# A change to a kernel

A Trainium2 kernel in raw Bass. Each change is traced through the code before it is run; then its result is given, and at the end why.

## The inputs

From the reference program:

~~~python
D_MODEL = 1024
BATCH = 1
SEQ = 512
DEPTH = 2
DEC_BATCH = 1
DEC_SEQ = 32
PAST_LEN = 256
CHUNK = 64
N_META = 16
A_HEADS = 8
A_NOPE = 64
A_ROPE = 32
A_V = 64
A_LORA = 256
ROPE_THETA = 10000.0
B_QHEADS = 8
B_KVHEADS = 2
B_G = B_QHEADS // B_KVHEADS
B_HD = 64
B_WINDOW = 128
B_WCHUNKS = B_WINDOW // CHUNK
C_HEADS = 4
C_DK = 128
C_DV = 256
C_LOWRANK = 16
C_TAU = 16.0
C_BLOCK = 16
D_FF = 4 * D_MODEL
N_BRANCH = 3
Q_BLOCK = 128
EPS = 1e-6
NEG = -1e30
SPLITS = (A_HEADS * A_NOPE, A_HEADS * A_ROPE, A_LORA, A_ROPE,
          B_QHEADS * B_HD, B_KVHEADS * B_HD, B_KVHEADS * B_HD,
          C_HEADS * C_DK, C_HEADS * C_DK, C_HEADS * C_DV, C_LOWRANK, C_HEADS * C_DV,
          N_BRANCH * D_MODEL)
D_IN = sum(SPLITS)
kernel_name = 'hybrid_mla_swa_gla_stream_step'
_drawn_inputs = setup_inputs
def setup_inputs(seed: int = 0) -> dict:
    key = jax.random.key(seed)
    ks = iter(jax.random.split(key, 32))
    def nrm(shape, scale=1.0):
        return scale * jax.random.normal(next(ks), shape, jnp.float32)
    def gain(shape):
        return 1.0 + 0.05 * jax.random.normal(next(ks), shape, jnp.float32)
    win = min(B_WINDOW, PAST_LEN)
    return {
        'x_prompt': nrm((BATCH, SEQ, D_MODEL)),
        'x_sample': nrm((DEC_BATCH, DEC_SEQ, D_MODEL)),
        'cache_A_ckv': nrm((DEPTH, DEC_BATCH, PAST_LEN, A_LORA)),
        'cache_A_krope': nrm((DEPTH, DEC_BATCH, PAST_LEN, A_ROPE)),
        'cache_A_meta_ckv': nrm((DEPTH, DEC_BATCH, N_META, A_LORA)),
        'cache_A_meta_krope': nrm((DEPTH, DEC_BATCH, N_META, A_ROPE)),
        'cache_B_k': nrm((DEPTH, DEC_BATCH, win, B_KVHEADS, B_HD)),
        'cache_B_v': nrm((DEPTH, DEC_BATCH, win, B_KVHEADS, B_HD)),
        'cache_B_meta_k': nrm((DEPTH, DEC_BATCH, N_META, B_KVHEADS, B_HD)),
        'cache_B_meta_v': nrm((DEPTH, DEC_BATCH, N_META, B_KVHEADS, B_HD)),
        'state_C': nrm((DEPTH, DEC_BATCH, C_HEADS, C_DK, C_DV), 0.5),
        'meta_tokens': nrm((N_META, D_MODEL)),
        'g_pre_mix': gain((DEPTH, D_MODEL)),
        'w_in': nrm((DEPTH, D_MODEL, D_IN), D_MODEL ** -0.5),
        'g_kv': gain((DEPTH, A_LORA)),
        'w_uk': nrm((DEPTH, A_LORA, A_HEADS, A_NOPE), A_LORA ** -0.5),
        'w_uv': nrm((DEPTH, A_LORA, A_HEADS, A_V), A_LORA ** -0.5),
        'b_sinks': nrm((DEPTH, B_QHEADS), 0.5),
        'w_alpha': nrm((DEPTH, C_LOWRANK, C_HEADS * C_DK), C_LOWRANK ** -0.5),
        'b_alpha': nrm((DEPTH, C_HEADS * C_DK), 0.1),
        'g_gla': gain((DEPTH, C_DV)),
        'w_up_a': nrm((DEPTH, A_HEADS * A_V, D_MODEL), (A_HEADS * A_V) ** -0.5),
        'w_up_b': nrm((DEPTH, B_QHEADS * B_HD, D_MODEL), (B_QHEADS * B_HD) ** -0.5),
        'w_up_c': nrm((DEPTH, C_HEADS * C_DV, D_MODEL), (C_HEADS * C_DV) ** -0.5),
        'w_out': nrm((DEPTH, D_MODEL, D_MODEL), D_MODEL ** -0.5),
        'g_post_mix': gain((DEPTH, D_MODEL)),
        'g_pre_mlp': gain((DEPTH, D_MODEL)),
        'w_ff1': nrm((DEPTH, D_MODEL, D_FF), D_MODEL ** -0.5),
        'w_ff2': nrm((DEPTH, D_FF, D_MODEL), D_FF ** -0.5),
        'g_post_mlp': gain((DEPTH, D_MODEL)),
    }
def setup_inputs(seed=0):
    import zlib
    import numpy as np
    out = dict(_drawn_inputs(seed))
    spreads = {}
    factors = {'b_sinks': 8.0}
    for name, (base, spread) in spreads.items():
        noise = np.random.default_rng([zlib.crc32(name.encode()), seed]).standard_normal(out[name].shape)
        drawn = base * np.exp(spread * noise) if base else spread * noise
        out[name] = jnp.asarray(drawn.astype(out[name].dtype))
    for name, factor in factors.items():
        out[name] = (out[name] * factor).astype(out[name].dtype)
    return out
~~~

## The kernel

This version passes the check below. Parts that the changes do not touch are left out, as marked.

~~~python
import concourse.bass as bass
from concourse import mybir
from contextlib import ExitStack
import numpy as np
F32 = mybir.dt.float32
F32R = mybir.dt.float32r
ALU = mybir.AluOpType
ACT = mybir.ActivationFunctionType
AX = mybir.AxisListType
P = 128
D = 1024
KD = D // P
SEQ, META, DEC = 512, 16, 32
T = SEQ + META + DEC
HALF = T // 2
DEPTH = 2
CHUNK = 64
# ... lines 18 to 25 left out
BLK = 16
# ... lines 27 to 29 left out
META0, SAMP0 = SEQ, SEQ + META
MIXED = META + DEC
# ... lines 32 to 38 left out
SUPER = [(META0, META)] + [(128 * i, 128) for i in range(SEQ // 128)] + [(SAMP0, DEC)]
# ... lines 40 to 72 left out
NCONST = _at
# ... lines 74 to 88 left out
    def done(self, engine, name=None):
        self.count[engine] += 1
        if name is not None:
            key = engine, self.layer, name
            assert key not in self.seen, key
            self.seen[key] = self.count[engine]
        return 1
    def mark(self, engine, name):
        self.seen[engine, self.layer, name] = self.count[engine]
    def at(self, engine, name, layer):
        if self.known is None:
            return 1
        return self.known[engine, layer, name]
def build(nc, io, known):
    st = Steps(known)
    ctx = ExitStack()
    with ctx:
        def sem(name):
            return ctx.enter_context(nc.semaphore(name))
        base = 16512
        place = {"next": base}
        def at(name, shape, dt, offset):
            size = 4 * int(np.prod(shape[1:]))
            assert offset + size <= 229344, (name, offset + size)
            return nc.alloc_sbuf_tensor_at(name, shape, dt, offset=offset)
# ... lines 114 to 148 left out
        const = at("const", [P, NCONST], F32, r_const)
        par = at("par", [P, DEPTH * NPARAM], F32, r_par)
        g_pre_mix = at("g_pre_mix", [P, DEPTH * KD], F32, r_gpre)
        def c_(name, rows=P):
            a, w = CONST[name]
            return const[0:rows, a:a + w]
# ... lines 155 to 159 left out
        def wt(name, shape, dt=F32, off=None):
            size = 4 * int(np.prod(shape[1:]))
            if off is None:
                off = wk["next"]
                wk["next"] += (size + 31) // 32 * 32
            return at(name, shape, dt, off), off
        kra, _ = wt("kra", [P, T])
        keep = wk["next"]
        state, _ = wt("state", [P, 8, C_DV])
        amat, _ = wt("amat", [P, T])
        ktok, _ = wt("ktok", [P, 6, 128])
        ebl = [wt(f"ebl{i}", [P, T])[0] for i in range(2)]
        cproj = [wt(f"cproj{i}", [P, 6, T])[0] for i in range(2)]
        kend, _ = wt("kend", [P, T])
        bcum = [wt(f"bcum{i}", [P, T])[0] for i in range(2)]
        zlog, _ = wt("zlog", [P, T])
# ... lines 176 to 181 stand in the diff
            at_ += n
        assert wk["next"] <= 229344, wk["next"]
        gsq = at("gsq", [P, 2, T], F32, r_x)
        oh = at("oh", [P, 2, T], F32, r_x + 2 * row)
        vtok = at("vtok", [P, 6, 256], F32, r_x + 4 * row)
        qe = at("qe", [P, T], F32, r_x + 4 * row + 6144)
        gsig = sig
        cksq = at("cksq", [P, 2, T], F32, r_oc + 14 * row)
        ckv_off = 229344 - 2 * row
        assert wk["next"] <= ckv_off
        ckv = at("ckv", [P, KL, T], F32, ckv_off)
        q_cat = at("q_cat", [P, A_HEADS, T], F32, keep)
        oa_raw = at("oa_raw", [P, 4, 2, T], F32, keep)[:, :, 0, :]
        oa_lo = at("oa_lo", [P, 4, 2, T], F32R, keep)[:, :, 0, :]
        oa_hi = at("oa_hi", [P, 4, 2, T], F32R, keep)[:, :, 1, :]
        wk["next"] = keep + 8 * row
        k_cat, k_off = wt("k_cat", [P, A_HEADS, KCOLS])
        qr = at("qr", [P, 2, T], F32, k_off + 6 * 4 * KCOLS)
        qcos = at("qcos", [P, T], F32, k_off + 4 * 4 * KCOLS)
        cct = at("cct", [P, KL, CKEYS], F32, r_x + 4 * row)
        va, _ = wt("va", [P, 4, 512])
        va_48, _ = wt("va_48", [P, 512])
        va_mix, va_cm = va_48[0:MIXED, :], va_48[64:64 + META, :]
        va_c, _ = wt("va_c", [P, 2, 512])
        p_off = wk["next"]
        prob = [wt(f"prob{i}", [P, 1056 + 2 * META * i])[0] for i in range(2)]
# ... lines 208 to 210 left out
        ptf, _ = wt("ptf", [P, 2, 512])
        pt_last, _ = wt("pt_last", [P, 2, 128])
# ... lines 213 to 216 left out
        stat, _ = wt("stat", [P, 2, 24])
# ... lines 218 to 227 left out
        v_own, _ = wt("v_own", [P, 4, 128])
        v_prev, _ = wt("v_prev", [80, 3, 128])
        v_mix, _ = wt("v_mix", [MIXED, 128])
        kb_c, _ = wt("kb_c", [P, WIN + META])
        vb_c, _ = wt("vb_c", [P, 128])
        vb_cm, _ = wt("vb_cm", [META, 128])
        ptf_b = [ptf, wt("ptf_second", [P, 2, 512])[0]]
        ptm_b, _ = wt("ptm_pair", [META, 2, 192])
        vb_keys, _ = wt("vb_keys", [P, 3, META + CHUNK])
        assert wk["next"] <= p_off, (wk["next"], p_off)
        dps = [ctx.enter_context(nc.psum_tensor(f"dense{i}", [P, 512], F32)) for i in range(2)]
        ps = ctx.enter_context(nc.psum_tensor("att", [P, 6, 512], F32))
        S0, S1, M_, T0, T1, O_ = range(6)
        PAIRS = [slice(0, 2), slice(3, 5)]
        pe_done, act_done, dve_done, pool_done = (sem(n) for n in ("pe_done", "act_done", "dve_done", "pool_done"))
        w_loaded = [sem(f"w_loaded{s}") for s in range(len(w_at))]
        par_loaded = sem("par_loaded")
        spilled = sem("x_spilled")
# ... lines 246 to 257 left out
        DENSE_BANKS = [dps[0][:, 0:HALF], dps[1][:, 0:HALF]] + [ps[:, b, 0:HALF] for b in (T0, T1, M_, O_)]
        TWO, THREE, SIX = range(2), (0, 1, 4), range(6)
        FOUR = (0, 1, 4, 5)
        OWN, PREV = (S0, T0), (S1, T1)
# ... lines 262 to 268 stand in the diff
            [(ckv, 256, 128, va[:, 2, :]), (ckv, 384, 128, va[:, 3, :])],
            [(cct, 0, 128, va_c[:, 0, :]), (cct, 128, 128, va_c[:, 1, :])],
            [(cct, PAST, META, va_cm[:, :]), (ckv, META0, MIXED, va_mix[:, :])],
# ... lines 272 to 275 left out
        PAIR_BANK = (S0, S1, T0)
        def level_of(m):
            a, n = LEVEL_AT[m]
            return level[:, a:a + n]
        def level_mask(m, rows, width):
            a = CONST["selrep"][0] + 64 * LEVELS.index(m)
            return const[0:rows, a:a + width].bitcast(mybir.dt.int32)
        def halves_of(m, ap):
            v = ap.rearrange("p (g c t) -> p g c t", c=2, t=m)
            return v[:, :, 0, :], v[:, :, 1, :]
        def spans_of(m):
            if m > 16:
                return [((0, SEQ), (0, SEQ))]
# ... lines 289 to 298 stand in the diff
            if s == 0:
                return "act"
            if s < 4:
                return "dve"
            return "act" if s % 2 == 0 else "dve"
        def program(block):
            H = (slice(0, HALF), slice(HALF, T))
            def A(e, n, layer=None):
                return st.at(e, n, st.layer if layer is None else layer)
# ... lines 308 to 622 left out
            def bank(u, o, hf):
# ... lines 624 to 652 left out
            def prob_view(j, i):
                nk = key_count("a", i)
                c0 = 2 * key_count("a", 0) if i == 4 else 0
# ... lines 656 to 664 left out
            def prob_mixed(j):
                c0 = 2 * key_count("a", 0)
# ... lines 667 to 742 left out
            def _(pe):
# ... lines 744 to 840 left out
                def gla(h, s):
                    pr = cproj[h % 2]
                    q, kk = pr[:, 0, :], pr[:, 1, :]
                    if s == "p z":
# ... lines 845 to 847 left out
                        else:
                            pe.wait_ge(dve_done, A("dve", f"gla amat {h - 1} 1"))
# ... lines 850 to 853 left out
                    if s == "p lev 0":
# ... lines 855 to 859 left out
                        for i, pair in enumerate(PAIR):
                            pe.wait_ge(dve_done, A("dve", f"gla lev {h} {i}"))
                            for n_, m in ((1, pair[1]), (0, pair[0])):
                                e = level_of(m)
                                rows = 64 if m == 64 else P
                                for sb in range(4):
                                    c0 = 256 * n_ + 64 * sb
                                    late = halves_of(m, e[:, 128 * sb:128 * sb + 128])[1]
                                    mm = pe.matmul(ps[0:rows, PAIR_BANK[i], c0:c0 + 64].rearrange("p (g t) -> p g t", t=m),
                                                   e[:, 128 * sb:128 * sb + rows], late, start=(n_ == 1 and sb == 0), stop=True,
                                                   skip_group_check=True)
                            mm.then_inc(pe_done, st.done("pe", f"gla lev {h} {i}"))
                    if s == "p lev 1":
                        pe.wait_ge(act_done, A("act", f"gla rstd {h - 1}" if h > 0 else "prep a 0"))
                        for sb in range(4):
                            c = slice(128 * sb, 128 * sb + 128)
                            mm = pe.matmul(ps[:, M_, c], kk[:, c], q[:, c], start=(sb == 0), stop=True, skip_group_check=True)
                        mm.then_inc(pe_done, st.done("pe", f"gla lev {h} 3"))
                        one = level_of(1)
                        pe.wait_ge(dve_done, A("dve", f"gla lev {h} 3"))
# ... lines 880 to 899 stand in the diff
                        pe.wait_ge(dve_done, A("dve", f"gla amat {h} 2"))
                        for i in range(4):
# ... lines 902 to 909 stand in the diff
                        pe.wait_ge(dve_done, A("dve", f"gla amat {h} 4"))
# ... lines 911 to 917 stand in the diff
                            mm.then_inc(pe_done, st.done("pe", f"gla vtok {h} {g}"))
                    if s == "p kv":
                        pe.wait_ge(act_done, A("act", f"gla vtok {h}"))
                        pe.wait_ge(act_done, A("act", f"gla ktok {h} 1"))
                        if h + 1 < C_HEADS:
                            pe.wait_ge(act_done, A("act", f"gla z {h + 1}"))
# ... lines 924 to 946 stand in the diff
                    if s == "p ms":
                        pe.wait_ge(dve_done, A("dve", f"gla sum {h}"))
                        for hf in range(2):
                            mm = pe.matmul(ps[:, (M_, O_)[hf], 0:HALF], c_("ones_v"), gsq[:, 0, H[hf]], start=True, stop=True)
                        mm.then_inc(pe_done, st.done("pe", f"gla ms {h}"))
                def prep_a(s):
                    if s in ("square", "load", "load cache"):
                        return
                    if s == 0:
                        pe.wait_ge(act_done, A("act", "ckv sq"))
                        for k in range(KL):
                            for hf in range(2):
                                mm = pe.matmul(ps[:, (M_, O_)[hf], 0:HALF], c_("ones_v"), cksq[:, k, H[hf]],
# ... lines 960 to 962 left out
                    pair = prep_pair(s).start
# ... lines 964 to 1033 left out
                def turn(br, j):
# ... lines 1035 to 1041 left out
                    if br == "a":
                        for a in range(2):
                            for kt in range(i + 1):
                                c0 = a * META + 128 * kt
# ... lines 1046 to 1055 left out
                def values(j):
# ... lines 1057 to 1072 left out
                    dst = ps[:, O_, 0:256]
                    if i == 0:
                        dst, mixed = ps[:, M_, 0:MIXED], slice(0, MIXED)
# ... lines 1076 to 1097 left out
                def b_scores(i):
# ... lines 1099 to 1105 left out
                    for g in range(B_G):
                        qc = slice(128 * i, 128 * i + 128) if i < 4 else slice(META0, T)
                        rows = P if i < 4 else MIXED
                        for n_ in range(2):
                            for t in range(2):
                                r64 = slice(64 * t, 64 * t + 64)
                                if i < 4:
                                    first = max(128 * i - CHUNK, 0)
                                    o, key = ((0, kb[r64, META0:SAMP0]), (META, kb[r64, first:128 * i + 128]))[n_]
                                    c0 = 208 * (g % 2) + o
                                else:
                                    o, key = ((0, kb_c[r64, :]), (WIN + META, kb[r64, META0:T]))[n_]
                                    c0 = 192 * (g % 2) + o
# ... lines 1119 to 1187 left out
            def _(act):
# ... lines 1189 to 1201 left out
                def link(ins, name=None):
                    ins.then_inc(act_done, st.done("act", name))
                    act.wait_ge(act_done, st.count["act"])
# ... lines 1205 to 1264 left out
                def square(u, hf, src):
# ... lines 1266 to 1269 left out
                    dst = nsum[:, 0, H[hf]] if n == 0 else nsum[:, 2, H[i % 2]]
# ... lines 1271 to 1279 left out
                def square_x(which, j, hf):
# ... lines 1281 to 1286 left out
                    dst = nsum[:, square_at(j), :].rearrange("p (a n) -> p a n", a=2)
                    act.activation(dst, x[:, 2 * j:2 * j + 2, H[hf]], ACT.Square).then_inc(act_done, st.done("act", f"sq {which} {j} {hf}"))
# ... lines 1289 to 1296 left out
                def spill():
# ... lines 1298 to 1303 left out
                    act.dma_start(io["x_spill"], x[:, :, :]).then_inc(spilled, 16)
                def gla(h, s):
# ... lines 1306 to 1320 left out
                    if s.startswith("v arg"):
                        i = int(s[-1])
                        act.wait_ge(pool_done, A("pool", f"gla arg {h} {i}"))
                        a, b = LEVEL_AT[PAIR[i][0]][0], sum(LEVEL_AT[PAIR[i][1]])
                        act.activation(level[:, a:b], level[:, a:b], ACT.Exp, scale=1.0 / 16).then_inc(act_done, st.done("act", f"gla arg {h} {i}"))
                        if i == 2:
# ... lines 1327 to 1330 left out
                            act.activation(level_of(1), odd, ACT.Exp, scale=1.0 / 16).then_inc(act_done, st.done("act", f"gla arg {h} 3"))
                    if s == "v end":
                        act.wait_ge(dve_done, A("dve", f"gla scan {h}"))
                        act.activation(ebl[h % 2][:, :], bcum[h % 2][:, :], ACT.Exp, scale=1.0 / 16).then_inc(act_done, st.done("act", f"gla eb {h}"))
                        act.wait_ge(pool_done, A("pool", f"gla kend {h}"))
                        act.activation(kend[:, :], kend[:, :], ACT.Exp, scale=1.0 / 16).then_inc(act_done, st.done("act", f"gla kend {h}"))
                    if s == "v vtok":
                        act.wait_ge(spilled, 16 * (l + 1))
                        if h > 0:
                            act.wait_ge(pe_done, A("pe", f"gla o {h - 1}"))
                        for g, pair in enumerate(VTOK_PAIRS):
                            act.wait_ge(pe_done, A("pe", f"gla vtok {h} {g}"))
                            if g < 2:
# ... lines 1344 to 1361 stand in the diff
                            act.wait_ge(dve_done, A("dve", f"gla out {h - 1} 1"))
                        link(act.activation(gsig[:, :, :], pr[:, 4:6, :], ACT.Abs))
                        link(act.activation(gsig[:, :, :], gsig[:, :, :], ACT.Exp, scale=-1.0))
# ... lines 1365 to 1367 left out
                    if s == "v o":
# ... lines 1369 to 1377 left out
                        act.activation(oh[:, :, 0:SEQ], ps[:, M_::3, :], ACT.Copy).then_inc(act_done, st.done("act"))
# ... lines 1379 to 1384 left out
                    if s == "v rstd":
# ... lines 1386 to 1388 left out
                        act.activation(rstd[:, :], rstd[:, :], ACT.Exp, scale=-0.5).then_inc(act_done, st.done("act", f"gla rstd {h}"))
# ... lines 1390 to 1393 left out
                def prep_a(s):
# ... lines 1395 to 1399 left out
                    if s == "load cache":
# ... lines 1401 to 1403 left out
                        act.wait_ge(pool_done, A("pool", "rope zero"))
# ... lines 1405 to 1422 left out
                    if s not in ("square", "load", "load cache", 0) and prep_evac(s) == "act":
                        act.wait_ge(pe_done, A("pe", f"prep a {s}"))
                        pair = prep_pair(s)
# ... lines 1426 to 1540 left out
            def _(dve):
                def link(ins, name=None):
                    ins.then_inc(dve_done, st.done("dve", name))
                    dve.wait_ge(dve_done, st.count["dve"])
# ... lines 1545 to 1567 left out
                def evac(u, outs, hfs):
# ... lines 1569 to 1574 left out
                    for o in (range(outs_of(kind)[0]) if outs is None else outs):
                        for hf in hfs:
# ... lines 1577 to 1579 left out
                            if kind.startswith("gate"):
                                dve.wait_ge(act_done, A("act", f"gate ln {u} {hf}"))
                                s = sig[:, n % 2, c]
                                ins = dve.scalar_tensor_tensor(s, src, 0.0, s, ALU.min, ALU.subtract)
# ... lines 1584 to 1613 left out
                            elif kind == "up_c":
# ... lines 1615 to 1617 left out
                                ins = dve.tensor_tensor(y[:, n, c], sig[:, n % 2, c], src, ALU.mult)
                            elif kind in ("up_a", "up_b"):
                                dve.wait_ge(act_done, A("act", f"sig {UIDX['gate_' + kind[-1], n + o]} {hf}"))
                                ins = dve.tensor_tensor(sig[:, o, c], sig[:, o, c], src, ALU.mult)
                            elif kind == "ff2":
# ... lines 1623 to 1627 left out
                                else:
                                    if hf == 0:
                                        dve.wait_ge(dve_done, A("dve", f"evac {UIDX['ff2', n - 8]} 0 1"))
                                    ins = dve.tensor_tensor(facc[:, m, c], facc[:, m, c], src, ALU.add)
# ... lines 1632 to 1704 left out
                def gla(h, s):
                    pr = cproj[h % 2]
                    q, kk = pr[:, 0, :], pr[:, 1, :]
                    if s == "v decay":
# ... lines 1709 to 1712 left out
                        for a, n in SUPER:
                            dve.tensor_tensor_scan(bcum[h % 2][:, a:a + n], c_("ones")[:, 0:n], lsig[:, a:a + n], 0.0, ALU.mult, ALU.add
                                                   ).then_inc(dve_done, st.done("dve", f"gla scan {h}" if a == SAMP0 else None))
                    if s.startswith("v lev"):
# ... lines 1717 to 1721 left out
                        for m in PAIR[i]:
                            for (e0, e1), (t0, t1) in spans_of(m):
# ... lines 1724 to 1727 left out
                                ins = dve.tensor_tensor(e_late, e_late, q_late, ALU.mult)
                                done = m == PAIR[i][1] and t1 in (SEQ if m == 32 else T,)
                                ins.then_inc(dve_done, st.done("dve", f"gla lev {h} {i}" if done else None))
                        if i == 2:
                            dve.wait_ge(act_done, A("act", f"gla arg {h} 3"))
                            odd = q.rearrange("p (g c) -> p g c", c=2)[:, :, 1]
                            dve.tensor_tensor(level_of(1), level_of(1), odd, ALU.mult).then_inc(dve_done, st.done("dve", f"gla lev {h} 3"))
                    if s == "v kend":
                        dve.wait_ge(act_done, A("act", f"gla kend {h}"))
                        dve.tensor_tensor(kend[:, :], kend[:, :], kk, ALU.mult).then_inc(dve_done, st.done("dve", f"gla kend {h}"))
# ... lines 1738 to 1740 left out
                        else:
                            dve.wait_ge(spilled, 16 * (l + 1))
                        dve.tensor_tensor(qe[:, :], ebl[h % 2][:, :], q, ALU.mult).then_inc(dve_done, st.done("dve", f"gla qe {h}"))
                    if s.startswith("v amat"):
                        i = int(s[-1])
                        dve.wait_ge(pe_done, A("pe", f"gla lev {h} {i}"))
                        if h == 0 and i == 0:
                            dve.wait_ge(pool_done, A("pool", "gla zero"))
                            dve.wait_ge(pool_done, A("pool", "level masks", -1))
                        frames = amat[:, 0:SEQ]
                        def masked(m, bank, c0):
                            out = frames.rearrange("p (b g c t) -> p b g c t", b=4, c=2, t=m)[:, :, :, 1, :]
# ... lines 1753 to 1762 stand in the diff
                                    ins = dve.tensor_copy(frames[0:64, :].rearrange("p (b c t) -> p b c t", b=4, c=2)[:, :, 1, :],
                                                          ps[0:64, S0, 0:256].rearrange("p (b t) -> p b t", b=4))
                                else:
                                    ins = masked(m, PAIR_BANK[i], 256 * n_)
                                link(ins, f"gla amat {h} {i}" if n_ == 1 else None)
                        elif i == 3:
                            mask = c_("ident").bitcast(mybir.dt.int32).rearrange("p (a t) -> p a t", a=1).to_broadcast([P, 4, 128])
                            link(dve.copy_predicated(frames.rearrange("p (b t) -> p b t", b=4), mask,
                                                     ps[:, M_, :].rearrange("p (b t) -> p b t", b=4)), f"gla amat {h} 3")
# ... lines 1772 to 1784 stand in the diff
                                                 ).then_inc(dve_done, st.done("dve", f"gla gate {h}"))
                        dve.wait_ge(act_done, A("act", f"gla gate {h}"))
                        dve.tensor_tensor(gsig[:, :, :], gsig[:, :, :], pr[:, 4:6, :], ALU.mult).then_inc(dve_done, st.done("dve", f"gla silu {h}"))
                    if s == "v state":
                        dve.wait_ge(pe_done, A("pe", f"gla kv {h}"))
                        dve.wait_ge(pool_done, A("pool", "gla zero"))
# ... lines 1791 to 1793 left out
                        for sb in range(6):
                            a, n = SUPER[sb]
                            bank = (S0, S1, T0)[sb // 2]
                            kv = ps[:, bank, 256 * (sb % 2):256 * (sb % 2) + 256]
# ... lines 1798 to 1814 left out
                def rotate(cosx, raw, pair, rows, name):
                    two = lambda ap: ap.rearrange("p (a n) -> p a n", a=2)
                    a, w = CONST["cos"]
                    dve.tensor_tensor(cosx, raw, const[rows, a:a + w], ALU.mult).then_inc(dve_done, st.done("dve"))
# ... lines 1819 to 1823 left out
                def prep_a(s):
# ... lines 1825 to 1831 left out
                    if s == 1:
# ... lines 1833 to 1835 left out
                        dve.wait_ge(pool_done, A("pool", "rope zero"))
                        dve.tensor_copy(k_rope[64:96, K_FRAME:KCOLS], kra[64:96, 0:SEQ]).then_inc(dve_done, st.done("dve"))
                        dve.tensor_copy(k_rope[64:96, K_META - DEC:K_META], kra[64:96, SAMP0:T]).then_inc(dve_done, st.done("dve"))
                        for c0 in (CKEYS, K_META):
                            dve.tensor_copy(k_rope[96:128, c0:c0 + META], kra[64:96, META0:SAMP0]
                                            ).then_inc(dve_done, st.done("dve", "rope k" if c0 == K_META else None))
# ... lines 1842 to 1849 left out
                    if s >= 4 and prep_evac(s) == "dve":
                        pair = prep_pair(s)
# ... lines 1852 to 1870 left out
                def att(br, j, up):
                    n = len(JOBS[br])
                    if j < n:
# ... lines 1874 to 1882 left out
                        if br == "a" and i < 4:
                            nf = 128 * (i + 1)
                            c0 = nf if i == 3 else META + nf
# ... lines 1886 to 1963 left out
                def b(i, what, up):
                    rows = P if i < 4 else MIXED
                    if what == "scores":
                        nk = key_count("b", i)
                        dve.wait_ge(pe_done, A("pe", f"b scores {i}"))
                        for t in range(2):
# ... lines 1970 to 1972 left out
                            for g in range(B_G):
                                got = ps[0:rows, OWN[t] + g // 2, (208 if i < 4 else 192) * (g % 2):(208 if i < 4 else 192) * (g % 2) + nk]
# ... lines 1975 to 1978 left out
                            if i == 0:
                                got = ps[:, OWN[t]:OWN[t] + 2, 0:416].rearrange("p b (g n) -> p b g n", g=2)[:, :, :, 0:META]
# ... lines 1981 to 2010 left out
                for at_step, (l, step) in enumerate(order):
# ... lines 2012 to 2038 left out
                    elif step[0] == "prep_b":
                        if step[1] == 1:
                            dve.wait_ge(pe_done, A("pe", "b vtok"))
                            dve.tensor_copy(v_prev[:, :, :].rearrange("p a n -> p (a n)"), ps[0:80, T1, 0:384]).then_inc(dve_done, st.done("dve"))
                            dve.tensor_copy(v_mix[:, :], ps[0:MIXED, T1, 384:512]).then_inc(dve_done, st.done("dve", "b vtok"))
# ... lines 2044 to 2056 left out
            def _(pool):
                def link(ins, name=None):
                    ins.then_inc(pool_done, st.done("pool", name))
                    pool.wait_ge(pool_done, st.count["pool"])
                def w_lo(u):
                    slot = slot_of[l, u]
                    pool.wait_ge(act_done, A("act", f"w hi {u}"))
                    pool.tensor_tensor(wlo[slot][:, :], wraw[slot][:, :], whi[slot][:, :].bitcast(F32), ALU.subtract
                                       ).then_inc(pool_done, st.done("pool", f"w lo {u}"))
                def lo_tile(lo, raw, hi, name, hname):
                    pool.wait_ge(act_done, A("act", hname))
                    pool.tensor_tensor(lo, raw, hi.bitcast(F32), ALU.subtract).then_inc(pool_done, st.done("pool", name))
                def evac(u, hfs):
# ... lines 2070 to 2077 left out
                    if kind in ("up_a", "up_b") and hfs[-1] == 1:
                        for o in range(2):
# ... lines 2080 to 2082 left out
                            pool.tensor_tensor(y[:, n + o, :], y[:, n + o, :], sig[:, o, :], ALU.add
                                               ).then_inc(pool_done, st.done("pool", f"y {kind[-1]} {n + o}"))
                def level_masks():
                    a = CONST["selrep"][0]
                    link(pool.memset(const[:, a:a + 64 * len(LEVELS)], 1.0))
                    for i, m in enumerate(LEVELS):
                        mask = const[:, a + 64 * i:a + 64 * i + 64].rearrange("p (g t) -> p g t", t=m)
                        link(pool.affine_select(mask, mask, [[-2 * m, 64 // m], [0, m]], ALU.is_ge, 0.0, base=0, channel_multiplier=1))
                        link(pool.affine_select(mask, mask, [[2 * m, 64 // m], [0, m]], ALU.is_ge, 0.0, base=m - 1, channel_multiplier=-1),
                             "level masks" if m == LEVELS[-1] else None)
                def gla(h, s):
                    bc = bcum[h % 2]
# ... lines 2095 to 2101 stand in the diff
                        if h > 0:
                            pool.wait_ge(pe_done, A("pe", f"gla lev {h - 1} 4"))
                        for m in PAIR[i]:
                            for (e0, e1), (t0, t1) in spans_of(m):
                                e_first, e_late = halves_of(m, level_of(m)[:, e0:e1])
                                b_first, b_late = halves_of(m, bc[:, t0:t1])
                                ref = b_first[:, :, m - 1:m].to_broadcast([P, (t1 - t0) // (2 * m), m])
                                pool.tensor_tensor(e_first, ref, b_first, ALU.subtract).then_inc(pool_done, st.done("pool"))
                                ins = pool.tensor_tensor(e_late, b_late, ref, ALU.subtract)
                                done = m == PAIR[i][1] and t1 in (SEQ if m == 32 else T,)
                                ins.then_inc(pool_done, st.done("pool", f"gla arg {h} {i}" if done else None))
                    if s == "v end":
                        if h > 0:
                            pool.wait_ge(pe_done, A("pe", f"gla ktok {h - 1} 1"))
                        for a, w, b in ((0, 128, 4), (META0, META, 1), (SAMP0, DEC, 1)):
                            src = bc[:, a:a + w * b].rearrange("p (b t) -> p b t", b=b)
                            pool.tensor_tensor(kend[:, a:a + w * b].rearrange("p (b t) -> p b t", b=b),
                                               src[:, :, w - 1:w].to_broadcast([P, b, w]), src, ALU.subtract
                                               ).then_inc(pool_done, st.done("pool", f"gla kend {h}" if a == SAMP0 else None))
                def att(br, j):
                    n = len(JOBS[br])
                    if j < n:
                        _, t, i = JOBS[br][j]
                        k = 2
                        for tile in tiles_of(br, i):
# ... lines 2127 to 2133 left out
                            pool.tensor_tensor(pb, pb, rs, ALU.mult
                                               ).then_inc(pool_done, st.done("pool", f"{br} prob {j}" if tile == tiles_of(br, i)[-1] else None))
# ... lines 2136 to 2138 left out
                def b(i, what):
                    if what == "sums":
                        for t in range(2):
# ... lines 2142 to 2145 left out
                            pool.tensor_tensor(pb, pb, rs, ALU.mult).then_inc(pool_done, st.done("pool", f"b prob {i} {t}"))
                    if what == "low":
                        lo_tile(ob_lo[:, :, BLOCKS[i]], ob_raw[:, :, BLOCKS[i]], ob_hi[:, :, BLOCKS[i]], f"ob lo {i}", f"ob hi {i}")
                for l, step in order:
# ... lines 2150 to 2158 left out
                    elif step == ("prep_a", "load"):
                        pool.wait_ge(pe_done, A("pe", f"gla lev {C_HEADS - 1} 4"))
                        pool.memset(k_rope[:, :], 0.0).then_inc(pool_done, st.done("pool", "rope zero"))
# ... lines 2162 to 2299 left out
    _, known = program(None)
    nc, _ = program(known)
# ... lines 2302 to 2312 left out
~~~

## The check

Each version is built for the chip and then run in the instruction-level simulator with its race detector on. The run must end, and the outputs must be finite and agree with the reference within bounds. A version can fail by a data race, a semaphore race, a deadlock, NaN or inf, wrong values, a read of memory that it has not written, or a refusal by the build. The simulator fills memory that was never written with NaN and refuses most reads of bytes that still belong to an earlier tile.

## Change 1, to the kernel above

~~~diff
--- before.py
+++ after.py
@@ -176,6 +176,7 @@
         ztmp, _ = wt("ztmp", [P, T])
         lsig, _ = wt("lsig", [P, T])
         level, _ = wt("level", [P, 2 * SEQ + (SEQ + DEC) + 3 * T + HALF])
+        tail_rows, _ = wt("tail_rows", [P, BLK + 1])
         LEVEL_AT, at_ = {}, 0
         for m, n in ((64, SEQ), (32, SEQ), (16, SEQ + DEC), (8, T), (4, T), (2, T), (1, HALF)):
             LEVEL_AT[m] = (at_, n)
@@ -262,7 +263,7 @@
         eps = c_("eps")
         STATE_IN = [0, 1, 2, 3, 4, 6]
         STATE_OUT = [1, 2, 3, 4, 5, 7]
-        VTOK_PAIRS = [(1, 2), (3, 4), (0, 5)]
+        VTOK_PAIRS = [(1, 2), (3, 4), (5,)]
         VTOK_BANKS = [M_, O_, T1]
         VA_TILES = [
             [(ckv, 0, 128, va[:, 0, :]), (ckv, 128, 128, va[:, 1, :])],
@@ -289,10 +290,8 @@
             if m == 16:
                 return [((0, SEQ), (0, SEQ)), ((SEQ, SEQ + DEC), (SAMP0, T))]
             return [((0, T), (0, T))]
-        TAIL, TAIL_SELF = {}, 2 * 128 + 4 * (META + DEC) // 2 + DEC // 2
-        for i, m in enumerate((1, 2, 4, 8, 16)):
-            a = 2 * 128 + i * (META + DEC) // 2
-            TAIL[m] = [(META0, META, a), (SAMP0, DEC, a + META // 2)] if m < 16 else [(SAMP0, DEC, a)]
+        TAIL = {m: 2 * 128 + i * MIXED // 2 for i, m in enumerate((1, 2, 4, 8, 16))}
+        TAIL_SELF = TAIL[16] + DEC // 2
         def prep_pair(s):
             return PAIRS[PREP_A.index(s) % 2]
         def prep_evac(s):
@@ -880,20 +879,18 @@
                         for sb in range(4):
                             pe.matmul(ps[:, O_, 64 * sb:64 * sb + 64], kk[:, 128 * sb:128 * sb + 128], one[:, 64 * sb:64 * sb + 64],
                                       start=(sb == 0), stop=True, skip_group_check=True)
-                        for a, n, c0 in TAIL[1]:
-                            pe.matmul(ps[0:n, O_, c0:c0 + n // 2], kk[:, a:a + n], one[:, a // 2:a // 2 + n // 2],
+                        pe.matmul(ps[0:MIXED, O_, TAIL[1]:TAIL[1] + MIXED // 2], kk[:, META0:T], one[:, META0 // 2:T // 2],
+                                  start=False, stop=True, skip_group_check=True)
+                        for m in (2, 4, 8):
+                            e = level_of(m)
+                            late = halves_of(m, e[:, META0:T])[1]
+                            pe.matmul(ps[0:MIXED, O_, TAIL[m]:TAIL[m] + MIXED // 2].rearrange("p (g t) -> p g t", t=m), e[:, META0:T], late,
                                       start=False, stop=True, skip_group_check=True)
-                        for m in (2, 4, 8, 16):
-                            e = level_of(m)
-                            for a, n, c0 in TAIL[m]:
-                                a = SEQ if m == 16 else a
-                                late = halves_of(m, e[:, a:a + n])[1]
-                                pe.matmul(ps[0:n, O_, c0:c0 + n // 2].rearrange("p (g t) -> p g t", t=m), e[:, a:a + n], late,
-                                          start=False, stop=True, skip_group_check=True)
-                        for a, n in ((META0, META), (SAMP0, DEC)):
-                            c0 = TAIL_SELF + a - META0
-                            mm = pe.matmul(ps[0:n, O_, c0:c0 + n], kk[:, a:a + n], q[:, a:a + n], start=False, stop=True,
-                                           skip_group_check=True)
+                        e = level_of(16)
+                        pe.matmul(ps[0:MIXED, O_, TAIL[16]:TAIL[16] + DEC // 2], e[:, SEQ - META:SEQ + DEC], e[:, SEQ + DEC // 2:SEQ + DEC],
+                                  start=False, stop=True, skip_group_check=True)
+                        mm = pe.matmul(ps[0:MIXED, O_, TAIL_SELF:TAIL_SELF + MIXED], kk[:, META0:T], q[:, META0:T], start=False, stop=True,
+                                       skip_group_check=True)
                         mm.then_inc(pe_done, st.done("pe", f"gla lev {h} 4"))
                     if s == "p ktok":
                         pe.wait_ge(dve_done, A("dve", f"gla kend {h}"))
@@ -902,8 +899,7 @@
                             c = slice(128 * i, 128 * i + 128)
                             mm = pe.transpose(ps[:, T1, c], kend[:, c], c_("ident"))
                         mm.then_inc(pe_done, st.done("pe", f"gla ktok {h} 0"))
-                        for i, (a, n) in enumerate(((META0, META), (SAMP0, DEC))):
-                            mm = pe.transpose(ps[0:n, T0, 128 * i:128 * i + 128], kend[:, a:a + n], c_("ident"))
+                        mm = pe.transpose(ps[0:MIXED, T0, 0:128], kend[:, META0:T], c_("ident"))
                         mm.then_inc(pe_done, st.done("pe", f"gla ktok {h} 1"))
                     if s == "p vtok":
                         pe.wait_ge(dve_done, A("dve", f"evac {UIDX['cv', 2 * h + 1]} 0 1"))
@@ -911,7 +907,7 @@
                         pe.wait_ge(act_done, A("act", f"gla ktok {h} 0"))
                         for g, pair in enumerate(VTOK_PAIRS):
                             for c, sb in enumerate(pair):
-                                a, n = SUPER[sb]
+                                a, n = SUPER[sb] if sb < 5 else (META0, MIXED)
                                 for i in range(2):
                                     mm = pe.transpose(ps[0:n, VTOK_BANKS[g], 256 * c + 128 * i:256 * c + 128 * i + 128],
                                                       pr[:, 2 + i, a:a + n], c_("ident"))
@@ -924,23 +920,23 @@
                         for sb in range(6):
                             a, n = SUPER[sb]
                             bank = (S0, S1, T0)[sb // 2]
-                            mm = pe.matmul(ps[:, bank, 256 * (sb % 2):256 * (sb % 2) + 256], ktok[0:n, sb, :],
-                                           vtok[0:n, sb, :], start=(sb % 2 == 0), stop=True, skip_group_check=True)
+                            mm = pe.matmul(ps[:, bank, 256 * (sb % 2):256 * (sb % 2) + 256], ktok[:, sb, :],
+                                           vtok[:, sb if n == 128 else 5, :], start=(sb % 2 == 0), stop=True, skip_group_check=True)
                         mm.then_inc(pe_done, st.done("pe", f"gla kv {h}"))
                     if s == "p o":
                         pe.wait_ge(dve_done, A("dve", f"gla state {h}"))
                         for vt in range(2):
-                            for sb in range(6):
-                                a, n = SUPER[sb]
-                                if n == 128:
+                            for sb in range(1, 6):
+                                a, n = SUPER[sb] if sb < 5 else (META0, MIXED)
+                                if sb < 5:
                                     dst = ps[:, (M_, O_)[vt], a:a + n]
                                 else:
-                                    dst = ps[:, T1, 48 * vt + a - SEQ:48 * vt + a - SEQ + n]
-                                first = (sb == 1) or (vt == 0 and sb == 0)
-                                pe.matmul(dst, vtok[0:n, sb, 128 * vt:128 * vt + 128], amat[0:n, a:a + n],
-                                          start=first, stop=(sb == 0), skip_group_check=True)
-                                if sb == 0:
-                                    continue
+                                    dst = ps[:, T1, MIXED * vt:MIXED * vt + MIXED]
+                                first = sb == 1 or (vt == 0 and sb == 5)
+                                pe.matmul(dst, vtok[:, sb, 128 * vt:128 * vt + 128], amat[:, a:a + n],
+                                          start=first, stop=False, skip_group_check=True)
+                                if sb == 5:
+                                    dst, a, n = dst[:, META:MIXED], SAMP0, DEC
                                 mm = pe.matmul(dst, state[:, STATE_IN[sb], 128 * vt:128 * vt + 128],
                                                qe[:, a:a + n], start=False, stop=True, skip_group_check=True)
                         mm.then_inc(pe_done, st.done("pe", f"gla o {h}"))
@@ -1344,18 +1340,20 @@
                                 act.activation(vtok[:, pair[0]:pair[0] + 2, :], ps[:, VTOK_BANKS[g], :].rearrange("p (c n) -> p c n", c=2),
                                                ACT.Copy).then_inc(act_done, st.done("act"))
                             else:
-                                for c, sb in enumerate(pair):
-                                    n = SUPER[sb][1]
-                                    act.activation(vtok[0:n, sb, :], ps[0:n, T1, 256 * c:256 * c + 256], ACT.Copy
-                                                   ).then_inc(act_done, st.done("act", f"gla vtok {h}" if c == 1 else None))
+                                if h == 0:
+                                    act.wait_ge(pool_done, A("pool", "gla tail zero"))
+                                act.activation(vtok[0:MIXED, 5, :], ps[0:MIXED, T1, 0:256], ACT.Copy
+                                               ).then_inc(act_done, st.done("act", f"gla vtok {h}"))
                     if s == "v ktok":
                         act.wait_ge(pe_done, A("pe", f"gla ktok {h} 0"))
                         act.activation(ktok[:, 1:5, :], ps[:, T1, :].rearrange("p (a n) -> p a n", a=4), ACT.Copy
                                        ).then_inc(act_done, st.done("act", f"gla ktok {h} 0"))
                         act.wait_ge(pe_done, A("pe", f"gla ktok {h} 1"))
-                        for i, (sb, n) in enumerate(((0, META), (5, DEC))):
-                            act.activation(ktok[0:n, sb, :], ps[0:n, T0, 128 * i:128 * i + 128], ACT.Copy
-                                           ).then_inc(act_done, st.done("act", f"gla ktok {h} 1" if i == 1 else None))
+                        if h == 0:
+                            act.wait_ge(pool_done, A("pool", "gla zero"))
+                        act.activation(ktok[0:META, 0, :], ps[0:META, T0, 0:128], ACT.Copy).then_inc(act_done, st.done("act"))
+                        act.activation(ktok[0:MIXED, 5, :], ps[0:MIXED, T0, 0:128], ACT.Identity, scale=tail_rows[0:MIXED, BLK:BLK + 1]
+                                       ).then_inc(act_done, st.done("act", f"gla ktok {h} 1"))
                     if s == "v silu":
                         act.wait_ge(act_done, A("act", f"evac {UIDX['cg', 2 * h + 1]} 0 1"))
                         if h >= 1:
@@ -1753,10 +1751,10 @@
                             got = ps[:, bank, c0:c0 + 256].rearrange("p (b g t) -> p b g t", b=4, t=m)
                             mask = level_mask(m, P, 64).rearrange("p (a g t) -> p a g t", a=1, t=m).to_broadcast([P, 4, 64 // m, m])
                             return dve.copy_predicated(out, mask, got)
-                        def masked_tail(m, a, n, c0):
-                            out = halves_of(m, amat[0:n, a:a + n])[1]
-                            got = ps[0:n, O_, c0:c0 + n // 2].rearrange("p (g t) -> p g t", t=m)
-                            return dve.copy_predicated(out, level_mask(m, n, n // 2).rearrange("p (g t) -> p g t", t=m), got)
+                        def masked_tail(m):
+                            out = halves_of(m, amat[0:MIXED, META0:T])[1]
+                            got = ps[0:MIXED, O_, TAIL[m]:TAIL[m] + MIXED // 2].rearrange("p (g t) -> p g t", t=m)
+                            return dve.copy_predicated(out, level_mask(m, MIXED, MIXED // 2).rearrange("p (g t) -> p g t", t=m), got)
                         if i < 3:
                             for n_, m in enumerate(PAIR[i]):
                                 if m == 64:
@@ -1772,13 +1770,11 @@
                         else:
                             link(masked(1, O_, 0))
                             for m in (1, 2, 4, 8):
-                                for a, n, c0 in TAIL[m]:
-                                    link(masked_tail(m, a, n, c0))
-                            link(dve.tensor_copy(amat[0:16, SAMP0 + 16:T], ps[0:16, O_, TAIL[16][0][2]:TAIL[16][0][2] + 16]))
-                            for a, n in ((META0, META), (SAMP0, DEC)):
-                                c0 = TAIL_SELF + a - META0
-                                link(dve.copy_predicated(amat[0:n, a:a + n], const[0:n, 0:n].bitcast(mybir.dt.int32), ps[0:n, O_, c0:c0 + n]),
-                                     f"gla amat {h} 4" if a == SAMP0 else None)
+                                link(masked_tail(m))
+                            link(dve.copy_predicated(amat[0:MIXED, SAMP0 + DEC // 2:T], tail_rows[0:MIXED, 0:BLK].bitcast(mybir.dt.int32),
+                                                     ps[0:MIXED, O_, TAIL[16]:TAIL[16] + DEC // 2]))
+                            link(dve.copy_predicated(amat[0:MIXED, META0:T], const[0:MIXED, 0:MIXED].bitcast(mybir.dt.int32),
+                                                     ps[0:MIXED, O_, TAIL_SELF:TAIL_SELF + MIXED]), f"gla amat {h} 4")
                     if s == "v silu":
                         dve.wait_ge(act_done, A("act", f"gla gate ln {h}"))
                         dve.scalar_tensor_tensor(gsig[:, :, :], pr[:, 4:6, :], 0.0, gsig[:, :, :], ALU.min, ALU.subtract
@@ -2095,7 +2091,14 @@
                     if s == "v decay" and h == 0:
                         pool.wait_ge(dve_done, A("dve", f"evac {UIDX['kralr', 0]} 0 1"))
                         pool.memset(amat[:, :], 0.0).then_inc(pool_done, st.done("pool"))
+                        pool.memset(ktok[:, 0:6:5, :], 0.0).then_inc(pool_done, st.done("pool"))
+                        link(pool.memset(tail_rows[:, :], 1.0))
+                        link(pool.affine_select(tail_rows[:, :], tail_rows[:, :], [[0, BLK + 1]], ALU.is_ge, 0.0, base=-META, channel_multiplier=1))
+                        link(pool.affine_select(tail_rows[:, 0:BLK], tail_rows[:, 0:BLK], [[0, BLK]], ALU.is_ge, 0.0,
+                                                base=META + BLK - 1, channel_multiplier=-1))
                         link(pool.memset(state[:, 0, :], 0.0), "gla zero")
+                        pool.wait_ge(spilled, 16 * (l + 1))
+                        pool.memset(vtok[:, 5, :], 0.0).then_inc(pool_done, st.done("pool", "gla tail zero"))
                     if s.startswith("v arg"):
                         i = int(s[-1])
                         pool.wait_ge(dve_done, A("dve", f"gla scan {h}"))
~~~

### Trace

1. The diff, in order.
- New tile `tail_rows` [128, 17] after `level`.
- `VTOK_PAIRS[2]` becomes `(5,)`.
- `TAIL[m]` becomes one column number in bank `O_`; `TAIL_SELF` is derived from it.
- "p lev 1": one 48-row matmul per level in place of separate 16-row and 32-row ones.
- "p ktok": one transpose into `T0`. "p vtok": third group takes columns 512:560 into `T1`.
- "p kv": all 128 rows of `ktok` and `vtok`. "p o": meta and sample in one 48-column block in `T1`.
- ACT: `vtok` slot 5 as 48 rows; `ktok` slots 0 and 5; waits on "gla tail zero" and "gla zero".
- DVE: tail masks on 48 rows; two `copy_predicated` instructions.
- Pool: memsets of `ktok` slots 0 and 5 and of `vtok` slot 5, building of `tail_rows`, a wait on `spilled`.

2. Columns in `O_`. MIXED = 48, so TAIL = 256, 280, 304, 328, 352 for m = 1, 2, 4, 8, 16. Each of the first four takes 24 columns, ending at 352. m = 16 takes 16, ending at 368, which is `TAIL_SELF`; 48 more ends at 416, under 512. The frame products use 0:256 and their first has `start=(sb == 0)` over 128 rows. That clears the bank's bits in all four quadrants, so each tail matmul with `start=False` finds clear bits on its disjoint columns and overwrites, as the Trainium skill's PSUM page states.

3. Do the operand shapes agree? For m = 8, `level_of(8)` has 560 columns; 512:560 holds three groups of 16, and `halves_of` gives late [128, 3, 8] = 24. For m = 2: 12 by 2. For m = 1, `one` has 280 columns and 256:280 is used. Groups of 2m ≤ 16 start at 512, so none crosses the meta/sample border at 528. All match their destinations.

4. m = 16. The level holds 544 columns, with 512:544 for tokens 528:560. The stationary slice 496:544 is 48 columns: 496:512 land in rows 0..15 as unwanted frame values, 512:528 in rows 16..31 (the first half), 528:544 in rows 32..47. The moving slice 528:544 is the late half. All those columns are written by the two spans of m = 16. Could the unwanted part be infinite? Its arguments are `ref - b_first` and `b_late - ref` on sums of log-sigmoids, none positive, so the exponentials stay at most 1. The values are finite and masked out.

5. The mask. `memset` 1.0; the first select keeps p − 16 ≥ 0 on all 17 columns; the second keeps 31 − p ≥ 0 on columns 0:16. Columns 0:16 are therefore 1 on rows 16..31, exactly the first half, and column 16 is 1 from row 16 upward. Both selects are in place and each preceding instruction is waited for through `link`. The pattern widths 17 and 16 agree with the slices.

6. DVE masks on 48 rows. `level_masks` gives column (g, t) a one where 2mg ≤ p ≤ 2mg + m − 1. For m = 8 and 24 columns: g = 0, 1, 2, rows 0..7, 16..23, 32..39. For m = 1: p = 2g up to 46. Local token equals row because the frame now starts at 512. The self part uses `const[0:48, 0:48]`, the same identity corner as before, merely larger. The cross block rows 0..15 by columns 528:560 gets no write after `amat` is zeroed. The tail region of `amat` is the same set of positions on each head, so nothing stale from h − 1 survives.

7. `amat` rows 48..127 in columns 512:560 are now read by "p o". The pool memset covers `amat[:, :]`; frames touch only 0:512. Those rows are zero.

8. `vtok` slot 5 rows 48..127 are read in "p kv" and "p o". They are zeroed by `pool.memset(vtok[:, 5, :], 0.0)`. ACT writes rows 0:48 only after `A("pool", "gla tail zero")` at h = 0, and PE waits on "gla vtok". Later heads rewrite only rows 0:48, so the zeros hold. Slot 0 of `vtok` is no longer written: does anyone read it? "p kv" uses slot 5 for sb = 0, and "p o" starts at sb = 1. No printed reader remains.

9. `vtok` overlays x. The memset must follow the spill and every reader of x. `pool.wait_ge(spilled, 16 * (l + 1))` orders the DMA; the full 16 per DMA means its data has moved, and the semaphore already serves layer by layer. Other x readers feed the normalised input that the `kralr` matmuls contract in full, and the pool waited for `evac kralr 0 1`. Their order comes through that chain, although the normalisation lines are left out.

10. Can the new pool wait deadlock? ACT issues the spill, and ACT's "v arg 0" waits for the pool. A spill placed after ACT's "v arg 0" would close a cycle. The order list and the waits in `spill()` are left out. DVE needs the same count at h = 0 before `qe`, and the spill needs only x, which is complete at the layer's start. Every release the pool gives earlier, "gla zero" among them, precedes the wait. No printed line closes a cycle; this remains the main unseen point.

11. `ktok`. `0:6:5` picks slots 0 and 5. Slot 0 gets rows 0..15 from `ps[0:16, T0, 0:128]`, the rest zero. Slot 5 gets rows 0..47 scaled by column 16: rows 0..15 become 0, rows 16..47 keep the sample keys. With `vtok` slot 5, sb = 0 sums the meta rows only and sb = 5 the sample rows only. The scale is a [48, 1] SBUF operand, which an ACTIVATE accepts per partition. ACT waits "gla zero" at h = 0, which counts the `ktok` memset and the `tail_rows` selects ahead of it.

12. "p o". For vt = 0: sb = 1 starts `M_`; sb = 5 starts `T1` at columns 0:48, then state goes to `dst[:, 16:48]` with columns 528:560 of `qe`, accumulating. For vt = 1: sb = 1 starts `O_`; sb = 5 writes 48:96 with `start=False` onto cleared bits. Columns equal the former `48 * vt + a - SEQ`, so readers are unaffected. The meta columns now never see `stop=True`; `last_mm` has no effect in hardware and the group check is skipped.

13. Banks and waits. `T1` takes the `vtok` transposes only after ACT "gla ktok h 0", as before. `T0` shrinks to 128 columns. The names "gla vtok", "gla ktok h 1" and "gla amat h 4" are still set on the last instruction of each piece.

14. `tail_rows` against overlays. It begins 72,416 bytes past `keep`, behind `level`, in the attention-side span of `ptf` or `pt_last`. Its last readers are ACT's `ktok` and DVE's `amat` 4 at h = 3. Attention probabilities need `q_cat`, which covers `amat` and `ktok` and so must come after those are consumed. Early loads named in print (`k_rope`, `cct`) lie elsewhere as far as shown. The growth is 96 bytes; the total against `ckv_off` cannot be formed.

15. Weighing. Arithmetic, masks, zero padding and bits all close. The riskiest new access is the pool's memset of `vtok` over x, closed by `pool.wait_ge(spilled, 16 * (l + 1))` with the `kralr` wait; the leftover doubt is the unseen place of the spill. The forecast is that the version passes.

Verdict before the run: it passes the check (chance of passing: 80 in 100).

### Result

The version failed with a data race.

~~~text
RaceCondition: Single-core race (core 0)
READ(tail_rows_125) without proper synchronization with prior op WRITE(k_rope_153) which is Pool instruction #95, but this READ is only synchronized with Pool instructions through #93.
Prior Instruction I-26782 :  PL Memset wait:S[pe_done]>=103 out=[dt.float32@k_rope_153_set:[[848, 128], [1, 848]]] mode=Const constant=0  update:S[pool_done]++1
Current Instruction I-19686 : ACT Activation out=[dt.float32@ktok_113_set+640:[[768, 48], [1, 128]]] in=[dt.float32@att_set+1536:[[3072, 48], [1, 128]], 0, dt.float32@tail_rows_125_set+16:[[17, 48], [1, 1]], 0] func=ActivationFunctionType.Identity  update:S[act_done]++1
~~~

## Trying a fix

Current I-19686 is ACT's masked `ktok` slot 5 copy, reading column 16 of `tail_rows`. Prior I-26782 is Pool's memset of `k_rope`, Pool #95; the read is ordered only with Pool through #93. Both tensors share bytes. The memset waits only for PE's `gla lev 3 4` (`pe_done` 103), which frees `level` but not the later ACT read, likely head 3. DVE's cross-block mask in `amat` 4 has the same exposure: it starts after that very matmul. Adding `tail_rows` behind `level` set this off. A repair needs bytes kept until both reads end. `vtok` slot 0 is now unused; whatever reuses `vtok` must follow `p o`, which needs `ktok` and `amat`. Extra waits before the `k_rope` memset could close a cycle in the left-out order.

~~~diff
--- before.py
+++ after.py
@@ -177,5 +177,4 @@
         lsig, _ = wt("lsig", [P, T])
         level, _ = wt("level", [P, 2 * SEQ + (SEQ + DEC) + 3 * T + HALF])
-        tail_rows, _ = wt("tail_rows", [P, BLK + 1])
         LEVEL_AT, at_ = {}, 0
         for m, n in ((64, SEQ), (32, SEQ), (16, SEQ + DEC), (8, T), (4, T), (2, T), (1, HALF)):
@@ -186,4 +185,5 @@
         oh = at("oh", [P, 2, T], F32, r_x + 2 * row)
         vtok = at("vtok", [P, 6, 256], F32, r_x + 4 * row)
+        tail_rows = at("tail_rows", [P, BLK + 1], F32, r_x + 4 * row)
         qe = at("qe", [P, T], F32, r_x + 4 * row + 6144)
         gsig = sig
@@ -2093,10 +2093,10 @@
                         pool.memset(amat[:, :], 0.0).then_inc(pool_done, st.done("pool"))
                         pool.memset(ktok[:, 0:6:5, :], 0.0).then_inc(pool_done, st.done("pool"))
+                        link(pool.memset(state[:, 0, :], 0.0), "gla zero")
+                        pool.wait_ge(spilled, 16 * (l + 1))
                         link(pool.memset(tail_rows[:, :], 1.0))
                         link(pool.affine_select(tail_rows[:, :], tail_rows[:, :], [[0, BLK + 1]], ALU.is_ge, 0.0, base=-META, channel_multiplier=1))
                         link(pool.affine_select(tail_rows[:, 0:BLK], tail_rows[:, 0:BLK], [[0, BLK]], ALU.is_ge, 0.0,
                                                 base=META + BLK - 1, channel_multiplier=-1))
-                        link(pool.memset(state[:, 0, :], 0.0), "gla zero")
-                        pool.wait_ge(spilled, 16 * (l + 1))
                         pool.memset(vtok[:, 5, :], 0.0).then_inc(pool_done, st.done("pool", "gla tail zero"))
                     if s.startswith("v arg"):
~~~

The mask's 68 bytes fit in the 1024 bytes of `vtok` slot 0, away from `k_rope`, and are written only after `spilled`. The mask's two readers follow Pool's `gla arg` or `gla kend`, both later than the mask in Pool order, so no wait is added. The new risk is a left-out early write into slot 0, such as the load of `cct`, though it likely waits for `p o`. A second race elsewhere may have been hidden; passing is still the likelier outcome. Chance of passing: 84 in 100.

The patched version passed the check.

The run bears out the overlap with `k_rope`: with `tail_rows` in `vtok` slot 0 and no wait added, the check passes. The patch cures the fault, though it was not run on a chip. It gives up slot 0 as spare space and the building of the mask before the spill wait. That whatever reuses slot 0 follows "p o" rests on left-out lines. Waits by Pool before the memset, on ACT's "gla ktok 3 1" and DVE's "gla amat 3 4", are another place to mend; they are untested, and whether they close a cycle rests on the left-out order.

## Why change 1 failed

The engines run in parallel and only semaphores order them, as the Trainium skill's overview states. Before the change the pool's wait sufficed, because PE's tail products were the last use of `level`.

On a chip the values could be wrong, if the memset lands before the read. A zeroed scale gives zero sample keys in `ktok` slot 5, and so wrong state. That outcome is not run.

The trace in hindsight. Step 14 went wrong. It named the right last readers, "ACT's `ktok` and DVE's `amat` 4 at h = 3", then closed with "Early loads named in print (`k_rope`, `cct`) lie elsewhere as far as shown". No printed line places `k_rope`, so nothing showed that, and for `k_rope` the message shows it false. Reasoning about `q_cat` covers only writers that come after the readers, not an early memset.

The printed clue was the pool's wait on `A("pe", f"gla lev {C_HEADS - 1} 4")` directly before `pool.memset(k_rope[:, :], 0.0)`. A wait on the last PE read of `level` suggests that `k_rope` lies over that area, and `tail_rows` starts where `level` ends, 72,416 bytes past `keep`. Setting that wait beside the last readers already named in the step would have exposed the gap.

Step 15 then ranked the `vtok` memset as the riskiest access and left the overlaid lifetime of `tail_rows` out. Steps 5 and 11, on the mask and on the scaled copy, hold.

To carry over. When a new tile is appended to a region that a later phase overlays, find the first write of each later tile to those bytes, early memsets included, and check that it is ordered, directly or through other waits, after the new tile's last read on every engine, rather than only after the last read of the old neighbour.
